# A change to a kernel

A Trainium2 kernel in raw Bass. Each change is traced through the code before it is run; then its result is given, and at the end why.

## The inputs

From the reference program:

~~~python
D_MODEL = 2048
BATCH = 1
SEQ = 256
DEPTH = 1
D_CONV = D_MODEL // 2
CONV_GROUPS = 16
CONV_WIDTH = 3
D_ATTN = D_MODEL - D_CONV
N_HEADS = 8
HEAD_DIM = D_ATTN // N_HEADS
D_MIX = D_CONV + D_ATTN
D_IN = 4 * D_CONV + 4 * D_ATTN
MOBA_BLOCK = 256
MOBA_TOPK = 3
Q_CHUNK = 64
EPS = 1e-6
CONV_WIDTH_2 = D_MODEL // 2
CONV_KERNEL = 31
SSM_WIDTH = D_MODEL // 2
SSM_GROUP = 16
SSM_GROUPS = SSM_WIDTH // SSM_GROUP
SSM_STATE = 64
N_BRANCHES = 2
IN_WIDTH = 2 * CONV_WIDTH_2 + SSM_WIDTH + N_BRANCHES * D_MODEL
PEER_HEADS = 8
PEER_KEYS = 128
PEER_EXPERTS = PEER_KEYS * PEER_KEYS
PEER_QDIM = 256
PEER_HALF = PEER_QDIM // 2
PEER_TOPK = 16
PEER_TOKEN_BLOCK = 128
RMS_EPS = 1e-6
LN_EPS = 1e-5
DT_MIN = 1e-3
DT_MAX = 1e-1
_drawn_inputs = setup_inputs
def setup_inputs(seed=0):
    out = dict(first_inputs(seed))
    for name, value in second_inputs(seed + 1).items():
        if name != "x":
            out[name + "_2"] = value
    return out
def setup_inputs(seed=0):
    import zlib
    import numpy as np
    out = dict(_drawn_inputs(seed))
    spreads = {}
    factors = {'norm_mix_2': 3.772,
     'b_gate_2': 26.162,
     'conv_b_dw_2': 13.373,
     'conv_ln_g_2': 13.105,
     'conv_ln_b_2': 24.348,
     'ssm_a_re_2': 64.0,
     'ssm_a_im_2': 19.653,
     'ssm_log_dt_2': 20.602,
     'ssm_b_re_2': 31.662,
     'ssm_b_im_2': 31.44,
     'ssm_c_re_2': 32.6,
     'ssm_c_im_2': 30.749,
     'norm_final_2': 20.167,
     'norm_ffn_2': 13.841}
    for name, (base, spread) in spreads.items():
        noise = np.random.default_rng([zlib.crc32(name.encode()), seed]).standard_normal(out[name].shape)
        drawn = base * np.exp(spread * noise) if base else spread * noise
        out[name] = __import__('jax').numpy.asarray(drawn.astype(out[name].dtype))
    for name, factor in factors.items():
        out[name] = (out[name] * factor).astype(out[name].dtype)
    return out
~~~

## The kernel

This version passes the check below. Parts that the changes do not touch are left out, as marked.

~~~python
from contextlib import ExitStack, contextmanager
import concourse.bass as bass
import concourse.mybir as mybir
F32 = mybir.dt.float32
F32R = mybir.dt.float32r
I32 = mybir.dt.int32
U32 = mybir.dt.uint32
BF16 = mybir.dt.bfloat16
ALU = mybir.AluOpType
ACT = mybir.ActivationFunctionType
AX_X = mybir.AxisListType.X
P = 128
T = 256
TT = T // P
D = 2048
KD = D // P
HALF = D // 2
KH = HALF // P
HEADS = 8
HEAD_DIM = P
EPS = 1e-6
LN_EPS = 1e-5
GROUPS, STATE, GCH = 64, 64, 16
PAIRS = GROUPS // 2
HPAIRS = PAIRS // 2
CHUNK = 16
CHUNKS = T // CHUNK
TAPS2 = 31
PEER_H, PEER_K, KEYS = 8, 16, 128
# ... lines 30 to 32 left out
PICKS = PEER_H * PEER_K
KU = 8
UG = D - KU * P
CV = 1024
VG = D - CV
CBANKS = CV // 512
PRELOADED = (2, 3, 4)
QUERY_RING = [t for t in range(16) if t not in PRELOADED]
RING = 3
U_AT = len(QUERY_RING)
PAIR_SLABS = KEYS // 2
V_AT = U_AT + PAIR_SLABS
QUARTERS, QKEYS = 4, KEYS // 4
CLAIM = PAIR_SLABS // QUARTERS
# ... lines 47 to 58 stand in the diff
U_USES = [ROW[:TT * PICKS].count(b) for b in range(ROWS)]
GROUP = 4
GROUPS_T = P // GROUP
CHUNK_T = 8
AHEAD, HELD = 6, 6
DRAIN_SLABS = 3
# ... lines 65 to 115 left out
C_GATE, C_CB, C_LNG, C_LNB, C_SKIP = 128, 160, 168, 176, 184
C_FINAL = 192
# ... lines 118 to 124 left out
class Chain:
    def __init__(self, eng, sem):
        self.eng, self.sem, self.n, self.base = eng, sem, 0, 0
# ... lines 128 to 130 left out
    def wait(self, but=0):
        self.eng.wait_ge(self.sem, self.base + (self.n - but))
    def do(self, ins):
        self.step(ins)
        self.wait()
    @contextmanager
    def loop(self, start, end, steps):
        before = self.n
# ... lines 139 to 143 left out
def build(nc, d):
    ctx = ExitStack()
    with ctx:
        def sb(name, shape, dt=F32):
            return ctx.enter_context(nc.sbuf_tensor(name, shape, dt))
        def sem(name):
            return ctx.enter_context(nc.semaphore(name))
# ... lines 151 to 167 left out
        ps = ctx.enter_context(nc.psum_tensor("ps", [P, 8, 512], F32))
# ... lines 169 to 191 left out
        eps_c, ln_eps_c = small[:, 0:1], small[:, 1:2]
        att_nmax, att_max, att_sum, att_rsum = small[:, 2:4], small[:, 4:6], small[:, 6:8], small[:, 8:10]
        out_parts, out_ss, out_sd, out_rs = small[:, 54:58], small[:, 10:12], small[:, 12:14], small[:, 14:16]
# ... lines 195 to 197 left out
        out_cols = small[:, 16:24].rearrange("p (t c) -> p t c", t=TT)
# ... lines 199 to 206 left out
        y_tok = norm_ws[:, 0:TT * VG].rearrange("p (a b) -> p a b", a=TT)
# ... lines 208 to 224 left out
        second_half = x_f[:, 3584:3840].bitcast(BF16)[:, 0:TT * PICKS]
# ... lines 226 to 238 left out
        gain_diag, gain_b = pairs_f[:, 4096:6144], pairs_f[:, 6144:8192]
        y_out = pairs_f[:, 8192:12288].rearrange("p (t n) -> p t n", t=TT)
        out_junk = pairs_f[:, 12288:16384]
        rows = [work[:, 2048 + 1024 * n:3072 + 1024 * n] for n in range(BASE_ROWS)] \
# ... lines 243 to 247 left out
        ps_v = ps[:, 0:TT * CBANKS, :].rearrange("p (t c) n -> p t c n", t=TT)
# ... lines 249 to 289 left out
        spread_abs, hot_ready = sem("spread_abs"), sem("hot_ready")
        chosen, chosen_summed = sem("chosen"), sem("chosen_summed")
        whole_turned, dots_ready, gelu_ready, w_ready, w_turned = (
            sem(n) for n in ("whole_turned", "dots_ready", "gelu_ready", "w_ready", "w_turned"))
        pair_ready, pair_done, pair_copied = sem("pair_ready"), sem("pair_done"), sem("pair_copied")
        gathered = [sem(f"gathered{n}") for n in range(ROWS)]
        row_free = [sem(f"row_free{n}") for n in range(ROWS)]
# ... lines 297 to 302 stand in the diff
        M_TOK, M_S = [M_B + 4, M_B + 5], []
        TOKENS = [(t, g) for t in range(TT) for g in range(KU // 4, 4)]
        def tokens_after(n):
            return (2, 3) if n == 3 else ()
        for n in range(16):
            for u in tokens_after(n):
                M_TOK.append(M_B + 4 + len(M_TOK) + len(M_S))
# ... lines 310 to 313 left out
        def _(sp):
            for g in range(4):
                sp.dma_start(x_t[:, 4 * g:4 * g + 4, :], d["x"][:, 4 * g:4 * g + 4, :]).then_inc(x_in[g], 16)
            w_in, w_out, w_in2, w_val, w_gate, w_cv, w_out2, w_q = (d[n] for n in (
                "w_in", "w_out", "w_in_2", "ssm_w_val_2", "ssm_w_gate_2", "conv_w_out_2", "w_out_2", "peer_w_q_2"))
            def load(w, slab, last_tile):
                at = len(slab_ends)
                if at >= NSLAB:
                    sp.wait_ge(proj_done, slab_ends[at - NSLAB])
                sp.dma_start(w_raw[:, at % NSLAB, :], w[slab]).then_inc(raw_landed[at % NSLAB], 16)
                slab_ends.append(last_tile)
            slab_ends = []
            for t in range(32):
                if t == NSLAB:
                    sp.dma_start(b_nat, d["ssm_b"]).then_inc(b_in, 16)
                load(w_in, 4 * KH + t, TILE_IN + t + 1)
            for part in (0, 2, 1, 3):
                for t in range(KH):
                    load(w_in, part * KH + t, TILE_IN + len(slab_ends) + 1)
            for t in range(16):
                load(w_out, t, TILE_OUT + t + 1)
                if t == 8:
                    sp.wait_ge(y_final, 1 + KH)
                    sp.dma_start(ct, d["ssm_c"]).then_inc(c_in, 16)
# ... lines 338 to 348 left out
            sp.wait_ge(merged, KD)
            sp.dma_start(subt, d["peer_sub_keys_2"]).then_inc(subk_in, 16)
            for t in range(4, 16):
                load(w_out2, t, TILE_OUT2 + t + 1)
                if t in (8, 10, 12):
                    n = (t - 8) // 2
                    sp.dma_start(w_q_early[n], w_q[PRELOADED[n]]).then_inc(q_landed[n], 16)
            def load_tail(n, src):
                sp.dma_start(w_raw[:, n % RING, :], src).then_inc(tail_landed[n % RING], 16)
            for n, t in enumerate(QUERY_RING):
                sp.wait_ge(proj_done, TILE_OUT2 + 13 + n if n < RING else TILE_WQ + QUERY_RING[n - RING] + 1)
                load_tail(n, w_q[t])
                if n == RING - 1:
                    sp.wait_ge(proj_freed, freed(TILE_OUT2 + 16))
                    sp.dma_start(d["x_kept"], x_f).then_inc(x_kept, 16)
            for s in range(PAIR_SLABS):
                if s < RING:
                    sp.wait_ge(proj_done, TILE_WQ + QUERY_RING[U_AT + s - RING] + 1)
                else:
                    sp.wait_ge(u_done, s - RING + 1)
                load_tail(U_AT + s, d["peer_u_dense"][s])
                if s in (24, 40):
                    t = (24, 40).index(s)
                    sp.wait_ge(second_ready, t + 1)
                    sp.dma_start(d["second_kept"][t], second_half[:, t * PICKS:(t + 1) * PICKS]).then_inc(second_kept, 16)
            for s in range(PAIR_SLABS):
                if s < RING:
                    sp.wait_ge(u_done, PAIR_SLABS + s - RING + 1)
                else:
                    sp.wait_ge(v_done, s - RING + 1)
                load_tail(V_AT + s, d["peer_v_dense"][s])
# ... lines 380 to 390 stand in the diff
            nc.gpsimd.memset(ident[:, :], 0.0).then_inc(consts_set, 1)
            nc.gpsimd.memset(ones[:, :], 1.0).then_inc(consts_ready, 1)
            pool.wait_ge(consts_set, 1)
            nc.gpsimd.affine_select(out=ident[:, :], in_=ident[:, :], compare_op=ALU.not_equal, fill=1.0, base=0,
                                    pattern=[[-1, P]], channel_multiplier=1).then_inc(consts_ready, 1)
            nc.gpsimd.memset(mask, 0.0).then_inc(mask_set, 1)
# ... lines 397 to 413 left out
            part_of = {first * PEER_K: n + 1 for n, (first, last) in enumerate(HEAD_PARTS)} \
                | {PICKS + first * PEER_K: len(HEAD_PARTS) + n + 1 for n, (first, last) in enumerate(LATE_PARTS)}
            for g in range(TT * PICKS):
                if g in part_of:
                    pool.wait_ge(picks_ready, part_of[g])
                b = ROW[g]
                if USES[g] > 0:
                    pool.wait_ge(row_free[b], USES[g])
                elif b < BASE_ROWS:
# ... lines 423 to 426 left out
            for g in range(TT * PICKS):
                s = TT * PICKS + g
                b = ROW[s]
                if USES[s] > 0:
                    pool.wait_ge(row_free[b], USES[s])
                if g < len(LATE_ORDER):
                    if b >= BASE_ROWS:
                        pool.wait_ge(u_done, PAIR_SLABS)
                    elif b in (2, 3):
                        pool.wait_ge(chosen, TT * GROUPS_T)
                    elif b in (4, 5):
# ... lines 438 to 442 left out
        def _(pe):
# ... lines 444 to 504 left out
            def out_product(t, order, ready):
# ... lines 506 to 509 left out
                for k in order:
                    pe.wait_ge(y_final, ready(k))
                    src = HC0 + k if k < KH else Q0 + k - KH
                    mm = nc.tensor.matmul(ps_p[:, t % PSLOTS, :], w[:, k, :], slot(src), start=(k == order[0]), stop=(k == order[-1]))
                mm.then_inc(proj_done, 1)
            def wide_pair(i, early, ready, place):
# ... lines 516 to 521 left out
                for first, last in ((0, early), (early, KD)):
                    for j, (t, high, low, out) in enumerate(parts):
# ... lines 524 to 526 left out
                        for k in range(first, last):
# ... lines 528 to 541 left out
            def sum_square(n, count, q0, r):
# ... lines 543 to 545 left out
                nc.tensor.matmul(ps_n[:, 0:T], ones[:, :], sq[:, n % SQ, :], start=(n == 0),
                                 stop=(n == count - 1), skip_group_check=True).then_inc(sq_summed, 1)
# ... lines 548 to 553 left out
            for n in [*range(0, 8, 2), *range(8, KD)]:
                if n < 8:
                    pe.wait_ge(x_paired, n // 2 + 1)
                elif n < 12:
# ... lines 558 to 595 left out
            for t in range(8):
                wide_product(split_in(56 + t))
                for n in range(4):
                    if t < 2:
                        sum_square(4 * t + n, KH, 16, 10)
                    elif t in (4, 5):
# ... lines 602 to 717 left out
            def first_head(t, n):
                cols = slice(t * P, (t + 1) * P)
# ... lines 720 to 733 left out
            def turn_keys(t):
# ... lines 735 to 737 left out
                cols = slice(t * PICKS, (t + 1) * PICKS)
                nc.tensor.transpose(ps_keys[:, 0:P], first_key[:, cols], ident[:, :])
                nc.tensor.transpose(ps_keys[:, P:2 * P], second_key[:, cols], ident[:, :]).then_inc(keys_turned, 1)
# ... lines 741 to 765 left out
            def turn_weights(t):
                pe.wait_ge(w_ready, t + 1)
                nc.tensor.transpose(ps_turn[:, 2 * P + t * P:2 * P + (t + 1) * P], pick_w[:, t * PICKS:(t + 1) * PICKS], ident[:, :]).then_inc(w_turned, 1)
# ... lines 769 to 851 left out
            for t in range(TT):
# ... lines 853 to 857 left out
                mm.then_inc(block_done, 1)
        @block.scalar
        def _(act):
# ... lines 861 to 871 left out
            def split_minus_high(n):
# ... lines 873 to 876 left out
                nc.scalar.activation(w_high[:, i % NHIGH, :], w_raw[:, s % NSLAB, :], ACT.Copy, scale=-1.0).then_inc(minus_high, 1)
# ... lines 878 to 880 left out
            def square(n, q0, src):
                if q0 + n >= SQ:
                    act.wait_ge(sq_summed, q0 if n < SQ else q0 + n - SQ + 1)
                nc.scalar.activation(sq[:, n % SQ, :], src, ACT.Square).then_inc(squared, 1)
            def root(r, q_end, width, eps=eps_c, summed=sq_summed):
# ... lines 886 to 888 left out
                nc.scalar.activation(sdev[:, 0:T], ps_n[:, 0:T], ACT.Sqrt, bias=eps, scale=1.0 / width).then_inc(rooted, 1)
# ... lines 890 to 896 left out
            for n in range(12):
# ... lines 898 to 901 left out
                nc.scalar.activation(sq[:, n % SQ, :], x_t[:, n, :], ACT.Square).then_inc(squared, 1 if n < 11 else 5)
# ... lines 903 to 914 left out
            def head_inputs(head):
                act.wait_ge(sq_summed, KD)
                nc.scalar.activation(sq[:, 0, :], slot(head + Q0), ACT.Square).then_inc(head_squared, 1)
                nc.scalar.activation(sq[:, 1, :], slot(head + K0), ACT.Square).then_inc(head_squared, 1)
                act_copy(att_v, slot(head + V0)).then_inc(v_copied, 1)
            def one_head(head):
                act.wait_ge(head_summed, head + 1)
                act.wait_ge(rstd_ready, head + 1)
                nc.scalar.activation(sdev, ps_n, ACT.Sqrt, bias=eps_c, scale=1.0 / HEAD_DIM).then_inc(rooted, 1)
# ... lines 924 to 928 left out
                for j, (lo, hi) in enumerate(((0, P), (P, 3 * P))):
                    act.wait_ge(nmax_ready, head + 1)
                    nc.scalar.activation(att_p[:, lo:hi], att_s[:, lo:hi], ACT.Exp, bias=att_nmax[:, j:j + 1],
                                         scale=HEAD_DIM ** -0.5, accum_out=att_sum[:, j:j + 1]).then_inc(exp_ready, 1)
# ... lines 933 to 973 left out
            for k in range(KD):
# ... lines 975 to 979 left out
                src, dst = (Q0 + k, KH + k) if k < KH else (HC0 + k - KH, k - KH)
                act_copy(o_high[:, dst, :], slot(src)).then_inc(o_high_ready, 1)
                if k == 2:
                    conv_gate(7)
            def out_squares(tile0, split0, q0, c0, gained_at, beside=None):
                for n in range(KD):
# ... lines 986 to 991 left out
                    nc.scalar.activation(gained_at(n), x_t[:, n, :], ACT.Copy, scale=params[:, c0 + n:c0 + n + 1]).then_inc(gained, 1)
                    if beside is not None:
                        beside(n)
            def ssm_matrices(n):
# ... lines 996 to 1000 left out
                elif n == 12:
                    act.wait_ge(c_in, 16)
                    c_im = ct[:, 1].rearrange("p a b -> p (a b)")
                    nc.scalar.activation(c_im, c_im, ACT.Copy, scale=-1.0).then_inc(c_signed, 1)
            out_squares(TILE_OUT, SPLIT_OUT, 32, C_MIX, lambda n: gained_in[:, n, :], ssm_matrices)
            root(12, 1, D, summed=acc_summed)
# ... lines 1007 to 1014 left out
            def skip_matrix(a):
                nc.scalar.activation(skip_diag[:, a % 4, :], ident[:, :], ACT.Copy, scale=params[:, C_SKIP + a:C_SKIP + a + 1]).then_inc(skip_ready, 1)
# ... lines 1017 to 1025 left out
            for t, (kind, n) in enumerate(BRANCH):
# ... lines 1027 to 1030 left out
                if t > 0:
                    read_out(TILE_IN2, t, slot(BRANCH_SLOT[kind] + n), ACT.Sigmoid if kind == "sig" else ACT.Copy)
                if t in (SPLIT_AT - 3, SPLIT_AT - 2):
                    split_high(SPLIT_BRANCH + t - SPLIT_AT + 3)
                elif t in (SPLIT_AT, SPLIT_AT + 1):
# ... lines 1036 to 1046 left out
            for t in range(32):
                dst = slot(GA0 + t) if t < KD else slot(gb(t - KD))
                read_out(TILE_GATE, t, dst, ACT.Sigmoid, bias=params[:, C_GATE + t:C_GATE + t + 1])
# ... lines 1050 to 1053 left out
                elif t == SSM_OUT + 1:
                    for a in range(4):
                        ssm_gelu(a)
                elif t == LN_MEAN:
                    act.wait_ge(centred, 1)
                    nc.scalar.activation(sdev[:, 0:T], ps_n[:, 0:T], ACT.Copy, scale=1.0 / HALF).then_inc(rooted, 1)
                elif t == LN_SQUARE:
                    act.wait_ge(centred, 2)
                    for k in range(KH):
                        nc.scalar.activation(slot(LNSQ0 + k), slot(CONV0 + k), ACT.Square).then_inc(squared, 1)
                elif t == LN_VAR:
                    root(14, 56, HALF, ln_eps_c)
                elif t == LN_OUT:
                    for k in range(KH):
                        act.wait_ge(ln_scaled, k + 1)
                        nc.scalar.activation(slot(CONV0 + k), slot(CONV0 + k), ACT.Silu,
                                             bias=params[:, C_LNB + k:C_LNB + k + 1]).then_inc(conv_act, 1)
            for t in range(16):
# ... lines 1072 to 1074 left out
                elif t < 8:
                    skip_matrix(t)
                elif t in (11, 13):
# ... lines 1078 to 1085 left out
            for t in range(32):
# ... lines 1087 to 1089 left out
                read_out(TILE_VG, t, slot(val(u) + m), ACT.Copy if m < 2 else ACT.Sigmoid)
# ... lines 1091 to 1101 left out
            nc.scalar.activation(token_sd, ps_n[:, 0:16], ACT.Sqrt, bias=eps_c, scale=1.0 / D).then_inc(rooted, 1)
            def token_scaled(dst, src, t):
                return nc.scalar.activation(dst, src, ACT.Copy, scale=token_rs[:, t:t + 1])
# ... lines 1105 to 1136 left out
            def softmax_exp(t):
                cols = slice(t * PICKS, (t + 1) * PICKS)
                act.wait_ge(best_ready, t + 1)
                nc.scalar.activation(gates[:, cols], gates[:, cols], ACT.Exp).then_inc(best_exp, 1)
            def keys_out(t):
                cols = slice(t * PICKS, (t + 1) * PICKS)
                act.wait_ge(keys_turned, t + 1)
                act_copy(first_t[:, cols], ps_keys[:, 0:P])
                act_copy(second_t[:, cols], ps_keys[:, P:2 * P]).then_inc(keys_copied, 1)
            def spread_second(c):
                src = d["second_kept"].rearrange("t p n -> (t p n)")[c * CHUNK_T * P:(c + 1) * CHUNK_T * P]
                act.dma_start(spread[:, c % 2, :], src.unsqueeze(0).broadcast_to([P, CHUNK_T * P])).then_inc(spread_in[c % 2], 16)
            def second_compared(c):
# ... lines 1150 to 1153 left out
                nc.scalar.activation(hot, spread[:, c % 2, :], ACT.Abs, bias=minus_key).then_inc(spread_abs, 1)
# ... lines 1155 to 1157 left out
                nc.scalar.activation(hot, hot, ACT.Relu, bias=one_c, scale=-1.0).then_inc(hot_ready, 1)
# ... lines 1159 to 1162 left out
            def dots_gelu(t):
                cols = slice(t * PICKS, (t + 1) * PICKS)
                act.wait_ge(dots_ready, t + 1)
                nc.scalar.activation(pick_w[:, cols], dots[:, cols], ACT.Gelu_apprx_tanh).then_inc(gelu_ready, 1)
            act.wait_ge(iota_ready, 3)
            for s in range(PAIR_SLABS):
                if s == 20:
                    softmax_exp(0)
                elif s == 28:
                    keys_out(0)
                elif s == 2 * CLAIM:
                    for b in range(BASE_ROWS, BASE_ROWS + EARLY_ROWS):
                        act.wait_ge(row_free[b], U_USES[b])
                elif s == 44:
                    softmax_exp(1)
                elif s == 45:
                    keys_out(1)
                elif s == 3 * CLAIM:
# ... lines 1181 to 1183 left out
                elif s == PAIR_SLABS - 2:
                    for b in (2, 3):
                        act.wait_ge(row_free[b], U_USES[b])
# ... lines 1187 to 1206 left out
            act.wait_ge(v_done, CLAIM + 1)
            for k in range(KD):
                nc.scalar.activation(gain_diag[:, k * P:(k + 1) * P], ident[:, :], ACT.Copy,
                                     scale=params[:, C_FINAL + k:C_FINAL + k + 1]).then_inc(gain_turned, 1)
            for c in range(4):
                act.wait_ge(gain_spread, c + 1)
# ... lines 1213 to 1229 stand in the diff
            v = nc.vector
            v.memset(eps_c, EPS).then_inc(eps_ready, 1)
            v.memset(ln_eps_c, LN_EPS).then_inc(eps_ready, 1)
            v.memset(ps_p, 0.0).then_inc(proj_freed, PSLOTS)
            v.memset(ps_o, 0.0).then_inc(out_ready, 1)
            def gain_input(g):
# ... lines 1236 to 1264 left out
            def invert_root(r):
                dve.wait_ge(rooted, r)
                v.reciprocal(rstd[:, 0:T], sdev[:, 0:T]).then_inc(rstd_ready, 1)
# ... lines 1268 to 1284 left out
            def scal(out, in0, s1, s2, op0, op1):
                own.do(v.tensor_scalar(out, in0, s1, s2, op0, op1))
            def stt(out, in0, s, in1, op0, op1):
                own.do(v.scalar_tensor_tensor(out=out, in0=in0, scalar=s, in1=in1, op0=op0, op1=op1))
            def tt(out, a, b, op):
                own.do(v.tensor_tensor(out, a, b, op))
# ... lines 1291 to 1361 left out
            own.do(v.reciprocal(t1, t0))
# ... lines 1363 to 1378 left out
            while n < CHUNK:
# ... lines 1380 to 1382 left out
                for c, (p, q, op) in enumerate(((by_re, by_im, ALU.subtract), (by_im, by_re, ALU.add))):
                    own.step(v.tensor_tensor(s0, re, p, ALU.mult))
                    own.do(v.tensor_tensor(s1, im, q, ALU.mult))
                    own.do(v.tensor_tensor(powers[:, c, n:2 * n, :], s0, s1, op))
# ... lines 1387 to 1391 left out
            own.do(v.memset(b_diag, 0.0))
# ... lines 1393 to 1395 left out
            for c, (p, q, op) in enumerate(((f_re, f_im, ALU.subtract), (f_im, f_re, ALU.add))):
                input_tile(LAM_AFTER + 4 + c)
                own.step(v.tensor_tensor(pw3, b_nat[:, 0, :, :], p, ALU.mult))
                own.do(v.tensor_tensor(pw4, b_nat[:, 1, :, :], q, ALU.mult))
                for s in range(2):
                    half = slice(s * STATE, (s + 1) * STATE)
# ... lines 1402 to 1406 left out
            def conv_tap(tap):
                lag = 2 - tap
                for n in range(KH):
# ... lines 1410 to 1413 left out
                    else:
                        ins = v.scalar_tensor_tensor(out=y[:, lag:T], in0=u[:, 0:T - lag], scalar=w, in1=y[:, lag:T],
# ... lines 1416 to 1419 left out
            for head in range(HEADS):
                input_tile(24 + 4 * head + 1)
                dve.wait_ge(rooted, head + 2)
                v.reciprocal(rstd, sdev).then_inc(rstd_ready, 1)
# ... lines 1424 to 1432 left out
                own.do(v.tensor_tensor(att_s, ps_s, mask, ALU.add))
                own.step(v.tensor_reduce(att_max[:, 0:1], att_s[:, 0:P], AX_X, ALU.max))
                own.do(v.tensor_reduce(att_max[:, 1:2], att_s[:, P:3 * P], AX_X, ALU.max))
# ... lines 1436 to 1438 left out
                own.do(v.reciprocal(att_rsum, att_sum))
# ... lines 1440 to 1443 left out
                if head == HEADS - 2:
                    dve.wait_ge(proj_freed, freed(BG0))
                    own.do(v.tensor_tensor(slot(CG0, KH), slot(CG0, KH), slot(HC0, KH), ALU.mult))
# ... lines 1447 to 1480 left out
            for k in range(KD):
                src, dst = (Q0 + k, KH + k) if k < KH else (HC0 + k - KH, k - KH)
                dve.wait_ge(o_high_ready, KD + k + 1)
                v.tensor_tensor(o_low[:, dst, :], slot(src), o_high[:, dst, :], ALU.subtract).then_inc(o_low_ready, 1)
# ... lines 1485 to 1506 left out
            def operand_low(count, src, dst):
                dve.wait_ge(o_high_ready, count)
                v.tensor_tensor(o_low[:, dst, :], src, o_high[:, dst, :], ALU.subtract).then_inc(o_low_ready, 1)
# ... lines 1510 to 1513 left out
            def scan(half):
                dve.wait_ge(bu_freed, 16 * (half + 1))
                pairs = slice(HPAIRS * half, HPAIRS * half + HPAIRS)
                def rotate(here, source, j, width):
                    by_re, by_im = (prod[n][:, 0:2 * HPAIRS * width].rearrange("p (c r k) -> p c r k", c=2, r=HPAIRS) for n in range(2))
                    part = lambda c: source[:, c].unsqueeze(1).broadcast_to([P, 2, HPAIRS, width])
                    power = lambda table: table[:, :, j, pairs].unsqueeze(3).broadcast_to([P, 2, HPAIRS, width])
                    own.wait()
                    own.step(v.tensor_tensor(by_re, part(0), power(powers), ALU.mult))
                    own.step(v.tensor_tensor(by_im, part(1), power(crossed), ALU.mult))
# ... lines 1524 to 1531 left out
                last = xs[:, CHUNK - 1]
                for k in range(1, CHUNKS):
                    rotate(last[:, :, :, k:k + 1], last[:, :, :, k - 1:k], CHUNK - 1, 1)
                for j in range(CHUNK - 1):
                    rotate(xs[:, j, :, :, 1:CHUNKS], last[:, :, :, 0:CHUNKS - 1], j, CHUNKS - 1)
# ... lines 1537 to 1541 left out
            def conv(first, count, low, lags, base=SPLIT_GATE):
                for n in range(first, first + count):
                    dve.wait_ge(proj_freed, freed(TILE_IN2 + BRANCH.index(("sig", n)) + 1))
                    own.step(v.tensor_tensor(slot(GLU0 + n), slot(GLU0 + n), slot(SIG0 + n), ALU.mult))
                for lag in range(TAPS2):
                    for n in range(first, first + count):
                        own.wait(count - 1)
# ... lines 1549 to 1558 left out
            def centre():
                dve.wait_ge(rooted, 13)
                acc = slots[:, CONV0:CONV0 + KH, :]
                own.do(v.tensor_tensor(acc, acc, sdev[:, 0:T].unsqueeze(1).broadcast_to([P, KH, T]), ALU.subtract))
                v.tensor_copy(small[:, 46:47], small[:, 0:1]).then_inc(centred, 1)
                v.tensor_copy(small[:, 47:48], small[:, 0:1]).then_inc(rstd_ready, 1)
            def scale_conv():
                dve.wait_ge(rooted, 14)
                v.reciprocal(ln_rstd, sdev[:, 0:T]).then_inc(rstd_ready, 1)
# ... lines 1568 to 1576 left out
            def beside_scan(j):
                if j == 5:
                    centre()
                elif j == 10:
                    scale_conv()
                elif j in LOW_STEPS:
                    split_low(SPLIT_GATE + 19 + LOW_STEPS.index(j))
            def gate_values(u):
                dve.wait_ge(proj_freed, freed(TILE_VG + 4 * u + 4))
                own.do(v.tensor_tensor(slot(val(u), 2), slot(val(u), 2), slot(val(u) + 2, 2), ALU.mult))
# ... lines 1587 to 1626 left out
            v.reciprocal(token_rs, token_sd.rearrange("p (t c) -> p t c", t=TT)[:, :, 0]).then_inc(rstd_ready, 1)
            s4 = tk_s.rearrange("p (h c k) -> p h c k", h=PEER_H, c=2)
            def best16(src, val, idx):
                n = range(len(src))
                for half in range(2):
                    at = slice(8 * half, 8 * half + 8)
                    for m in n:
                        own.step(v.max(val[m][:, at], src[m]))
                    own.wait()
                    for m in n:
                        own.step(v.max_index(idx[m][:, at], val[m][:, at], src[m]))
                    if half == 0:
                        for m in n:
                            own.step(v.match_replace(src[m], val[m][:, at], src[m], -3.0e38))
                    own.wait()
            def head_picks(t, h):
# ... lines 1643 to 1651 left out
                own.do(v.tensor_tensor(tk_cand.rearrange("p (a b) -> p a b", a=16),
# ... lines 1653 to 1655 left out
            def experts(t, first, last):
                own.wait()
                dve.wait_ge(iota_ready, 1)
                n, at = (last - first) * PEER_K, slice(first * PEER_K, last * PEER_K)
                keys = slice(first * 2 * PEER_K, last * 2 * PEER_K)
                own.step(v.tensor_scalar(tk_hi[:, at], tk_pos[:, at], 4, None, ALU.logical_shift_right))
                own.step(v.tensor_scalar(tk_lo[:, at], tk_pos[:, at], 15, None, ALU.bitwise_and))
                own.do(v.tensor_copy(tk_if[:, keys], tk_iu[:, keys]))
                own.step(v.tensor_copy(tk_hif[:, at], tk_hi[:, at]))
                own.do(v.tensor_copy(tk_lof[:, at], tk_lo[:, at]))
                i4 = tk_if[:, keys].rearrange("p (h c k) -> p h c k", h=last - first, c=2)
                hot = onehot[:, 0:n * 16].rearrange("p (n a) -> p n a", a=16)
                hot4 = onehot[:, 0:n * 16].rearrange("p (h k a) -> p h k a", h=last - first, k=PEER_K)
                e1, e2 = (key[:, t * PICKS + first * PEER_K:t * PICKS + last * PEER_K] for key in (first_key, second_key))
                for c, (pos, e) in enumerate(((tk_hif, e1), (tk_lof, e2))):
                    own.do(v.tensor_tensor(hot, pos[:, at].unsqueeze(2).broadcast_to([P, n, 16]),
                                           iota16.unsqueeze(1).broadcast_to([P, n, 16]), ALU.is_equal))
                    own.do(v.tensor_tensor(hot4, hot4, i4[:, :, c, :].unsqueeze(2).broadcast_to([P, last - first, PEER_K, 16]), ALU.mult))
                    own.do(v.tensor_reduce(e, hot, AX_X, ALU.add))
                ids = picks[:, t * P + first * PEER_K:t * P + last * PEER_K]
                ins = v.scalar_tensor_tensor(out=ids, in0=e1, scalar=float(KEYS), in1=e2, op0=ALU.mult, op1=ALU.add)
                ins.then_inc(picks_ready, 1)
            def less_best(t):
                cols = slice(t * PICKS, (t + 1) * PICKS)
                own.wait()
                v.tensor_copy(second_half[:, cols], second_key[:, cols]).then_inc(second_ready, 1)
                g = gates[:, cols].rearrange("p (h k) -> p h k", h=PEER_H)
                best = tk_best.rearrange("p (h k) -> p h k", h=PEER_H)
                v.tensor_tensor(g, best, best[:, :, 0:1].broadcast_to([P, PEER_H, PEER_K]), ALU.subtract).then_inc(best_ready, 1)
            def softmax(t):
                g = gates[:, t * PICKS:(t + 1) * PICKS].rearrange("p (h k) -> p h k", h=PEER_H)
                dve.wait_ge(best_exp, t + 1)
                own.do(v.tensor_reduce(head_sum, g, AX_X, ALU.add))
                own.do(v.reciprocal(head_rs, head_sum))
                own.do(v.tensor_tensor(g, g, head_rs.unsqueeze(2).broadcast_to([P, PEER_H, PEER_K]), ALU.mult))
            def dot_row(g):
                b = ROW[g]
                dve.wait_ge(gathered[b], 16 * (USES[g] + 1))
                v.scalar_tensor_tensor(out=rows[b], in0=rows[b], scalar=1.0, in1=h_tok[:, g // PICKS, :], op0=ALU.mult,
                                       op1=ALU.mult, accum_out=dots[:, g:g + 1]).then_inc(row_free[b], 1)
            def choose(g):
                dve.wait_ge(chosen, g + 1)
                for a in range(GROUP):
                    tok = GROUP * g + a
                    picked = ps[:, g % 4, a * P:(a + 1) * P]
                    ins = v.scalar_tensor_tensor(out=picked, in0=iota_key, scalar=first_t[:, tok:tok + 1], in1=picked, op0=ALU.is_equal,
                                                 op1=ALU.mult, accum_out=whole_t[:, tok:tok + 1])
                ins.then_inc(chosen_summed, 1)
            def sum_dots(t):
                cols = slice(t * PICKS, (t + 1) * PICKS)
                dve.wait_ge(whole_turned, t + 1)
                v.scalar_tensor_tensor(out=dots[:, cols], in0=ps_turn[:, t * P:(t + 1) * P], scalar=token_rs[:, t:t + 1], in1=dots[:, cols],
                                       op0=ALU.mult, op1=ALU.add).then_inc(dots_ready, 1)
            def weigh(t):
                cols = slice(t * PICKS, (t + 1) * PICKS)
                dve.wait_ge(gelu_ready, t + 1)
                v.tensor_tensor(pick_w[:, cols], pick_w[:, cols], gates[:, cols], ALU.mult).then_inc(w_ready, 1)
            def weights_out(t):
                dve.wait_ge(w_turned, t + 1)
                own.do(v.tensor_copy(weight_t[:, t * P:(t + 1) * P], ps_turn[:, 2 * P + t * P:2 * P + (t + 1) * P]))
# ... lines 1716 to 1723 left out
            def add_row(g):
                s = TT * PICKS + g
                b, t = ROW[s], g // PICKS
                dve.wait_ge(gathered[b], 16 * (USES[s] + 1))
                if g % PICKS == 0:
                    v.tensor_scalar(y_tok[:, t, :], rows[b], pick_w[:, g:g + 1], None, ALU.mult).then_inc(row_free[b], 1)
                else:
                    v.scalar_tensor_tensor(out=y_tok[:, t, :], in0=rows[b], scalar=pick_w[:, g:g + 1], in1=y_tok[:, t, :],
                                           op0=ALU.mult, op1=ALU.add).then_inc(row_free[b], 1)
                dve.wait_ge(row_free[b], USES[s] + 1)
# ... lines 1734 to 1750 stand in the diff
            head_picks(0, 0)
            experts(0, 0, 1)
            dve.wait_ge(misc_freed, M_TOK[1] + 1)
            row_dots(0, 7)
            head_picks(0, 1)
            experts(0, 1, 2)
            row_dots(7, 19)
            head_picks(0, 2)
            experts(0, 2, 3)
            row_dots(19, 31)
# ... lines 1761 to 1763 left out
            row_dots(31, 44)
# ... lines 1765 to 1768 left out
            for h in range(8):
                row_dots(44 + 8 * h, 52 + 8 * h)
# ... lines 1771 to 1773 left out
                if h == 3:
                    experts(1, 0, 4)
            experts(1, 4, 8)
            less_best(1)
            dve.wait_ge(misc_freed, M_TOK[3] + 1)
            row_dots(108, 160)
# ... lines 1780 to 1791 stand in the diff
            weigh(0)
            for g in range(GROUPS_T + 3, GROUPS_T + AHEAD - 1):
                choose(g)
            weights_out(0)
            choose(GROUPS_T + AHEAD - 1)
            for g in range(GROUPS_T):
                if g == GROUPS_T - HELD + 1:
                    sum_dots(1)
                elif g == GROUPS_T - 3:
                    weigh(1)
                elif g == GROUPS_T - 1:
                    weights_out(1)
                place(g)
                if g > 0 and g - 1 + AHEAD < GROUPS_T:
                    choose(GROUPS_T + g - 1 + AHEAD)
            for g in range(GROUPS_T, TT * GROUPS_T):
# ... lines 1808 to 1820 stand in the diff
    kts = w.shape[0] // P
    n = SLAB // kts
    return w.reshape(kts, P, w.shape[1] // n, n).transpose(2, 1, 0, 3).reshape(-1, P, SLAB)
def table_parts(u, v):
    u_dense = u[:, 0:KU * P].reshape(PAIR_SLABS, 2, P, KU, P).transpose(0, 4, 1, 3, 2).reshape(PAIR_SLABS, P, 2 * KU * P)
    v_dense = v[:, 0:CV].reshape(PAIR_SLABS, 2, P, CV).transpose(0, 2, 1, 3).reshape(PAIR_SLABS, P, 2 * CV)
    return {"peer_u_dense": u_dense, "peer_v_dense": v_dense, "peer_u_rows": u[:, KU * P:], "peer_v_rows": v[:, CV:]}
def by_partition(a):
    return a.reshape(-1, P).T
def turned(inputs, np):
# ... lines 1831 to 1844 left out
    for n, name in enumerate(("ssm_c_re_2", "ssm_c_im_2")):
        part = inputs[name][0].reshape(KH, KH, GCH, STATE)
        for g in range(KH):
            c[STATE * (g % 2):STATE * (g % 2) + STATE, n, :, GCH * g:GCH * g + GCH] = part[:, g].transpose(2, 0, 1)
    return {"x": inputs["x"][0].T.reshape(KD, P, T).transpose(1, 0, 2), "params": params, "ssm_rates": rates, "ssm_b": b, "ssm_c": c,
            "peer_sub_keys_2": inputs["peer_sub_keys_2"][0].transpose(3, 0, 1, 2).reshape(P, 16, KEYS)}
def kernel(**inputs):
# ... lines 1852 to 1863 left out
    aps["out"] = nc.dram_tensor("out_y", (1, T, D), F32, kind="ExternalOutput").ap()
    aps["x_kept"] = nc.dram_tensor("x_kept", (P, KD * T), F32, kind="Internal").ap()
    aps["second_kept"] = nc.dram_tensor("second_kept", (TT, P, PICKS), BF16, kind="Internal").ap()
# ... lines 1867 to 1869 left out
~~~

## The check

Each version is built for the chip and then run in the instruction-level simulator with its race detector on. The run must end, and the outputs must be finite and agree with the reference within bounds. A version can fail by a data race, a semaphore race, a deadlock, NaN or inf, wrong values, a read of memory that it has not written, or a refusal by the build. The simulator fills memory that was never written with NaN and refuses most reads of bytes that still belong to an earlier tile.

## Change 1, to the kernel above

~~~diff
--- before.py
+++ after.py
@@ -47,12 +47,18 @@
 BASE_ROWS, EARLY_ROWS, MORE_ROWS = 6, 4, 2
 ROWS = BASE_ROWS + EARLY_ROWS + MORE_ROWS
 EARLY_COUNT = 100
-LATE_ORDER = (0, 1, 10, 11, 2, 3, 4, 5)
+FIRST_ORDER = (6, 7, 8, 9, 0, 1, 2, 3, 4, 5)
+LAST_ORDER = (4, 5, 0, 1)
+LAST_ROWS = 8
+LAST_AT = TT * PICKS - LAST_ROWS
+LATE_ORDER = (10, 11, 0, 1, 2, 3, 4, 5)
 def row_of(s):
     if s < EARLY_COUNT:
-        return s % (BASE_ROWS + EARLY_ROWS)
+        return FIRST_ORDER[s % len(FIRST_ORDER)]
+    if s < LAST_AT:
+        return (s - EARLY_COUNT) % BASE_ROWS
     if s < TT * PICKS:
-        return (s - EARLY_COUNT) % BASE_ROWS
+        return LAST_ORDER[(s - LAST_AT) % len(LAST_ORDER)]
     return LATE_ORDER[(s - TT * PICKS) % len(LATE_ORDER)]
 ROW = [row_of(s) for s in range(2 * TT * PICKS)]
 USES = [ROW[:s].count(ROW[s]) for s in range(len(ROW))]
@@ -297,6 +303,7 @@
         block_done, x_turned, x_added = sem("block_done"), sem("x_turned"), sem("x_added")
         y_ready, out_squared, out_added, out_rooted, normed, stored = (
             sem(n) for n in ("y_ready", "out_squared", "out_added", "out_rooted", "normed", "stored"))
+        half_squared, gain_applied, rs_ready, scaled = (sem(n) for n in ("half_squared", "gain_applied", "rs_ready", "scaled"))
         def freed(n):
             return n + PSLOTS
         M_B = 0
@@ -380,11 +387,17 @@
                 if s == CLAIM + RING:
                     sp.wait_ge(x_kept, 16)
                     sp.dma_start(pairs_f[:, 0:4096], d["x_kept"]).then_inc(x_back_in, 16)
-            for t in range(TT):
-                for part in range(4):
-                    cols = slice(part * 512, (part + 1) * 512)
-                    sp.wait_ge(normed, 4 * t + part + 1)
-                    sp.dma_start(d["out"][0, t * P:(t + 1) * P, cols], y_out[:, t, cols]).then_inc(stored, 16)
+            def store(t, part):
+                cols = slice(part * 512, (part + 1) * 512)
+                sp.dma_start(d["out"][0, t * P:(t + 1) * P, cols], y_out[:, t, cols]).then_inc(stored, 16)
+            for part in range(4):
+                sp.wait_ge(normed, part + 1)
+                store(0, part)
+            for n in range(2):
+                sp.wait_ge(scaled, n + 1)
+                store(1, n)
+                sp.wait_ge(normed, 4 + n + 1)
+                store(1, CBANKS + n)
             sp.wait_ge(stored, 16 * 4 * TT)
         @block.gpsimd
         def _(pool):
@@ -1213,17 +1226,27 @@
                 act_copy(gain_b[:, c * 512:(c + 1) * 512], ps[:, 4 + c, :]).then_inc(gain_ready, 1)
             nc.scalar.activation(small[:, 52:53], eps_c, ACT.Sqrt)
             act.wait_ge(v_done, 2 * CLAIM)
-            for t in range(TT):
-                act.wait_ge(y_ready, t + 1)
-                nc.scalar.activation(out_junk[:, t * 1024:t * 1024 + VG], y_tok[:, t, :], ACT.Square,
-                                     accum_out=out_cols[:, t, CBANKS:CBANKS + 1]).then_inc(out_squared, 1)
+            act.wait_ge(y_ready, 1)
+            nc.scalar.activation(out_junk[:, 0:VG], y_tok[:, 0, :], ACT.Square, accum_out=out_cols[:, 0, CBANKS:CBANKS + 1]).then_inc(out_squared, 1)
             for t in range(TT):
                 act.wait_ge(block_done, t + 1)
                 for c in range(CBANKS):
                     nc.scalar.activation(out_junk[:, 2048 + 1024 * t + 512 * c:2560 + 1024 * t + 512 * c], ps_v[:, t, c, :], ACT.Square,
                                          accum_out=out_cols[:, t, c:c + 1]).then_inc(out_squared, 1)
-                act.wait_ge(out_added, t + 1)
-                nc.scalar.activation(out_sd[:, t:t + 1], out_ss[:, t:t + 1], ACT.Sqrt, bias=eps_c, scale=1.0 / D).then_inc(out_rooted, 1)
+                if t == 0:
+                    act.wait_ge(out_added, 1)
+                    nc.scalar.activation(out_sd[:, 0:1], out_ss[:, 0:1], ACT.Sqrt, bias=eps_c, scale=1.0 / D).then_inc(out_rooted, 1)
+            last = 2 * TT * PICKS - 1
+            act.wait_ge(row_free[ROW[last]], USES[last] + 1)
+            nc.scalar.activation(out_junk[:, 1024:1536], y_tok[:, 1, 0:512], ACT.Square,
+                                 accum_out=out_cols[:, 1, CBANKS:CBANKS + 1]).then_inc(out_squared, 1)
+            act.wait_ge(out_added, 2)
+            nc.scalar.activation(out_sd[:, 1:2], out_ss[:, 1:2], ACT.Sqrt, bias=eps_c, scale=1.0 / D).then_inc(out_rooted, 1)
+            act.wait_ge(gain_applied, 1)
+            act.wait_ge(rs_ready, 1)
+            for c in range(CBANKS):
+                cols = slice(c * 512, (c + 1) * 512)
+                nc.scalar.activation(y_out[:, 1, cols], y_out[:, 1, cols], ACT.Copy, scale=out_rs[:, 1:2]).then_inc(scaled, 1)
         @block.vector
         def _(dve):
             own = Chain(dve, dve_step)
@@ -1734,17 +1757,34 @@
             def add_residual_rows(t):
                 dve.wait_ge(x_turned, t + 1)
                 v.tensor_tensor(y_tok[:, t, :], y_tok[:, t, :], ps_x[:, t, 0:VG], ALU.add).then_inc(y_ready, 1)
-            def finish(t):
-                dve.wait_ge(out_squared, TT + CBANKS * (t + 1))
-                v.tensor_reduce(out_ss[:, t:t + 1], out_cols[:, t, 0:CBANKS + 1], AX_X, ALU.add).then_inc(out_added, 1)
-                dve.wait_ge(out_rooted, t + 1)
-                own.do(v.reciprocal(out_rs[:, t:t + 1], out_sd[:, t:t + 1]))
+            def normed_part(t, part):
+                cols = slice(part * 512, (part + 1) * 512)
+                src = ps_v[:, t, part, :] if part < CBANKS else y_tok[:, t, part * 512 - CV:part * 512 - CV + 512]
+                v.scalar_tensor_tensor(out=y_out[:, t, cols], in0=src, scalar=out_rs[:, t:t + 1],
+                                       in1=gain_b[:, cols], op0=ALU.mult, op1=ALU.mult).then_inc(normed, 1)
+            def first_squares():
+                dve.wait_ge(out_squared, 1 + CBANKS)
+                v.tensor_reduce(out_ss[:, 0:1], out_cols[:, 0, 0:CBANKS + 1], AX_X, ALU.add).then_inc(out_added, 1)
+            def first_finish():
+                dve.wait_ge(out_rooted, 1)
+                own.do(v.reciprocal(out_rs[:, 0:1], out_sd[:, 0:1]))
                 dve.wait_ge(gain_ready, 4)
                 for part in range(4):
-                    cols = slice(part * 512, (part + 1) * 512)
-                    src = ps_v[:, t, part, :] if part < CBANKS else y_tok[:, t, part * 512 - CV:part * 512 - CV + 512]
-                    v.scalar_tensor_tensor(out=y_out[:, t, cols], in0=src, scalar=out_rs[:, t:t + 1],
-                                           in1=gain_b[:, cols], op0=ALU.mult, op1=ALU.mult).then_inc(normed, 1)
+                    normed_part(0, part)
+            def apply_gain():
+                dve.wait_ge(block_done, 2)
+                v.tensor_tensor(y_out[:, 1, 0:CV], ps_v[:, 1, :, :].rearrange("p c n -> p (c n)"), gain_b[:, 0:CV], ALU.mult).then_inc(gain_applied, 1)
+            def last_finish():
+                v.scalar_tensor_tensor(out=out_junk[:, 1536:2048], in0=y_tok[:, 1, 512:VG], scalar=1.0, in1=y_tok[:, 1, 512:VG], op0=ALU.mult,
+                                       op1=ALU.mult, accum_out=out_cols[:, 1, CBANKS + 1:CBANKS + 2]).then_inc(half_squared, 1)
+                dve.wait_ge(half_squared, 1)
+                dve.wait_ge(out_squared, 1 + 2 * CBANKS + 1)
+                v.tensor_reduce(out_ss[:, 1:2], out_cols[:, 1, 0:CBANKS + 2], AX_X, ALU.add).then_inc(out_added, 1)
+                dve.wait_ge(out_rooted, 2)
+                v.reciprocal(out_rs[:, 1:2], out_sd[:, 1:2]).then_inc(rs_ready, 1)
+                dve.wait_ge(rs_ready, 1)
+                for part in range(CBANKS, 4):
+                    normed_part(1, part)
             def row_dots(first, last):
                 for g in range(first, last):
                     dot_row(g)
@@ -1780,12 +1820,16 @@
             softmax(0)
             row_dots(160, 240)
             softmax(1)
-            row_dots(240, TT * PICKS)
+            row_dots(240, LAST_AT)
             dve.wait_ge(keys_copied, TT)
-            for g in range(TT * PICKS - len(set(ROW[TT * PICKS - BASE_ROWS:TT * PICKS])), TT * PICKS):
-                dve.wait_ge(row_free[ROW[g]], U_USES[ROW[g]])
+            for b in range(BASE_ROWS):
+                dve.wait_ge(row_free[b], ROW[:LAST_AT].count(b))
             for g in range(GROUPS_T + 1):
                 choose(g)
+                if g % 2 == 1 and g // 2 < LAST_ROWS:
+                    dot_row(LAST_AT + g // 2)
+            for b in LAST_ORDER:
+                dve.wait_ge(row_free[b], U_USES[b])
             sum_dots(0)
             for g in range(GROUPS_T + 1, GROUPS_T + 3):
                 choose(g)
@@ -1808,13 +1852,17 @@
                 place(g)
             for g in range(TT * PICKS):
                 add_row(g)
-                if g == PICKS + 64:
-                    add_residual_rows(0)
-                    dve.wait_ge(y_ready, 1)
-            add_residual_rows(1)
-            dve.wait_ge(y_ready, 2)
-            for t in range(TT):
-                finish(t)
+                if g in (PICKS + 64, PICKS + 72):
+                    t = (g - PICKS) // 72
+                    add_residual_rows(t)
+                    dve.wait_ge(y_ready, t + 1)
+                elif g == PICKS + 112:
+                    first_squares()
+                elif g == PICKS + 116:
+                    first_finish()
+                elif g == PICKS + 120:
+                    apply_gain()
+            last_finish()
 _DIRECT = ["w_in", "w_out", "w_in_2", "conv_w_out_2", "ssm_w_val_2", "ssm_w_gate_2", "w_out_2", "peer_w_q_2"]
 _IN_SLABS = ("w_in", "w_out", "w_in_2", "conv_w_out_2", "ssm_w_val_2", "ssm_w_gate_2", "w_out_2", "peer_w_q_2")
 def in_slabs(w):
~~~

### Trace

1. The hunks in order.
- Row tables: `FIRST_ORDER`, `LAST_ORDER`, `LAST_AT` = 248 and a reordered `LATE_ORDER` change `ROW`, `USES`, `U_USES`.
- Four new semaphores: `half_squared`, `gain_applied`, `rs_ready`, `scaled`.
- SP stores: tile 0 on `normed` 1..4, tile 1 on `scaled` 1, 2 and `normed` 5, 6.
- ACT tail: new order of squares, a square of `y_tok[:, 1, 0:512]`, an in-place scale of `y_out[:, 1]`.
- DVE: `finish` split into five functions; new `out_cols[:, 1, 3]`, `out_junk[:, 1536:2048]`.
- DVE: dot rows 248..255 moved among the `choose` calls; `row_free` waits rewritten.
- DVE: both residual adds and the tile 0 finish moved into the `add_row` loop.

2. Use counts. s < 100 gives each of rows 0..9 ten uses. s = 100..247 is 148 = 24·6 + 4 uses: rows 0..3 get 25, rows 4, 5 get 24. s = 248..255 is 4, 5, 0, 1, 4, 5, 0, 1. `U_USES` is 37, 37, 35, 35, 36, 36 for rows 0..5, 10 for rows 6..9: sum 216 + 40 = 256. The waits `ROW[:LAST_AT].count(b)` are 35, 35, 35, 35, 34, 34, all reached by `row_dots(240, 248)`. The later waits on rows 4, 5, 0, 1 (36, 36, 37, 37) follow dot rows issued at g = 1, 3, .., 15, so `sum_dots(0)` and `sum_dots(1)` see finished `dots`.

3. First gathers. g = 0..3 now use rows 6..9 with `USES` 0 and `b >= BASE_ROWS`, so only `picks_ready` guards them. Before, rows 6..9 were first written at g = 6..9. If the first head part covers 16 picks, the same `picks_ready` value guarded them, and rows 0..5 keep their `elif b < BASE_ROWS` branch. That branch body and `HEAD_PARTS` are left out.

4. Can the delayed dot rows deadlock? `choose(g)` waits `chosen`, fed by PE after ACT's slab loop. ACT waits `row_free[2]`, `row_free[3]` for 35 at slab 62; rows 2, 3 are absent from `LAST_ORDER`, so 35 is reached before the first `choose`. Rows 6..9 reach 10 by g = 99. The waits at `s == 3 * CLAIM` are left out. Gather 252 waits `row_free[4]` 35, given by dot 248 at g = 1; dot 252 runs at g = 9. In the late gathers, rows 10, 11 wait `u_done` 64 first, then row 0 waits `row_free[0]` 37, given at g = 13. No printed cycle arises.

5. Residual index. g = 192 gives t = 64 // 72 = 0; g = 200 gives t = 72 // 72 = 1. `y_tok[:, 1]` is first written at g = 128 by `tensor_scalar`, so the add at 200 lands on a partial sum and later rows add on. `add_row(200)` ends with its `row_free` wait, and `dve.wait_ge(y_ready, 2)` precedes `add_row(201)`. `x_turned` 2 comes from PE lines that are left out; PE does not read `y_tok` in the printed code, and the `v_done` chain it follows depends on `place`, which DVE issued earlier.

6. `out_squared` counts, in ACT order: y_tok 0 gives 1, `ps_v` t = 0 gives 2, 3, t = 1 gives 4, 5, the last half gives 6. `first_squares` waits 1 + 2 = 3 and reduces columns 0..2, all written. `last_finish` waits 1 + 4 + 1 = 6 and `half_squared` 1, then reduces columns 0..3 of tile 1. `out_cols` is 8 wide over 2 tiles, so column 3 exists; DVE writes it before the read. The halves 0:512 and 512:1024 cover `VG`. The junk ranges 0:1024, 1024:1536, 1536:2048, 2048:4096 are disjoint.

7. ACT's last square. `last` = 511, `ROW[511]` = `LATE_ORDER[255 % 8]` = 5, `USES` = 36 + 31 = 67, so the wait is 68, given by `add_row(255)`. The DVE square follows `dve.wait_ge(row_free[5], 68)`. Both only read `y_tok`, as do `normed_part(1, 2)` and `(1, 3)`.

8. Stores. `normed` is 1..4 from `first_finish`, 5 and 6 from parts 2, 3 of tile 1; SP waits 4 + n + 1 = 5, 6 before `store(1, 2 + n)`. `scaled` 1, 2 precede `store(1, 0)`, `store(1, 1)`. ACT's scale waits `gain_applied` and `rs_ready`. Eight stores give 128. `gain_b` in `apply_gain` is covered by the `gain_ready` 4 wait at g = 244.

9. `apply_gain` operand. `ps_v[:, 1, :, :]` is banks 2 and 3; `c n` merge because the bank stride is 512 elements. The Trainium skill, Advanced Engine Details and Errata, states that trn2 can read several PSUM banks in one instruction. One PSUM input only. Legal.

10. `apply_gain` against ACT on banks 2, 3. ACT runs `act.wait_ge(block_done, 2)`, then squares `ps_v[:, 1, 0, :]` (bank 2) and `ps_v[:, 1, 1, :]` (bank 3), raising `out_squared` to 4 and 5. DVE at g = 248 runs `dve.wait_ge(block_done, 2)` and reads the same banks on all 128 partitions. Does anything order the two? DVE's waits before that point include `out_squared` 3 (tile 0 squares only), `out_rooted` 1 (the Sqrt issued before the t = 1 squares), `gain_ready` 4, the `x_turned` and `y_ready` waits, the `gathered` and `row_free` waits. None follows count 4 or 5; the wait for 6 comes only in `last_finish`. ACT waits on nothing from `apply_gain` until after those squares. The removed `finish(1)` had `out_squared` ≥ 2 + 4 = 6 before its PSUM reads; that wait went with it. The Trainium skill, PSUM — Partial Sum Buffer, states that a ScalarE read and a VectorE read on one bank and quadrant collide, reads against reads included, and return wrong data. Both are released by the same `block_done` value, so the pair is unordered.

11. The tile 0 counterpart. `normed_part(0, 0)` and `(0, 1)` read banks 0, 1 after `out_squared` 3; ACT has finished those banks and moves to 2, 3. That one is ordered. `ps_x` is defined in lines left out, so its banks at g = 200 cannot be traced.

12. Weighing. Counts, coverage and stores agree, and no printed deadlock or build refusal appears. The one fault shown is step 10: ACT and DVE read PSUM banks 2 and 3 with no ordering on any schedule. The remaining doubt is whether the detector reports a read against a read by order or only by overlap in time. The forecast is a PSUM bank conflict.

Verdict before the run: it fails with a data race (chance of passing: 25 in 100).

### Result

The version failed with a data race.

~~~text
PsumBankConflict: PSUM bank conflict (core 0): DVE READ(ps) and the earlier Activation READ(ps) both use PSUM bank 2, partitions 0-31, and nothing orders them: the earlier instruction is Activation instruction #939 and engine DVE is only synchronized with Activation instructions through #938.
Prior Instruction I-15052 : ACT Activation wait:S[block_done]>=2 out=[dt.float32@pairs_set+15360:[[32768, 128], [1, 512]], dt.float32@small_set+20:[[64, 128], [1, 1]]] in=[dt.float32@ps_set+1024:[[4096, 128], [1, 512]], 0, 1, 0] func=ActivationFunctionType.Square  update:S[out_squared]++1
Current Instruction I-20254 : DVE TensorTensor wait:S[block_done]>=2 out=[dt.float32@pairs_set+10240:[[32768, 128], [1, 1024]]] in=[dt.float32@ps_set+1024:[[4096, 128], [1, 1024]], dt.float32@pairs_set+6144:[[32768, 128], [1, 1024]]] op=AluOpType.mult  update:S[gain_applied]++1
~~~

## Trying a fix

Step 10 already found this fault. Activation #939 is ACT's Square of `ps_v[:, 1, 0, :]` in bank 2, and DVE, synchronized through #938, runs `apply_gain` on `block_done` 2 alone. The repair must order it after both tile 1 squares, at `out_squared` 5.

~~~diff
--- before.py
+++ after.py
@@ -1774,4 +1774,5 @@
             def apply_gain():
                 dve.wait_ge(block_done, 2)
+                dve.wait_ge(out_squared, 1 + 2 * CBANKS)
                 v.tensor_tensor(y_out[:, 1, 0:CV], ps_v[:, 1, :, :].rearrange("p c n -> p (c n)"), gain_b[:, 0:CV], ALU.mult).then_inc(gain_applied, 1)
             def last_finish():
~~~

Count 5 follows ACT's squares of banks 2 and 3, so both reads precede the multiply. ACT needs only `out_added` 1, given at g = 240, and `block_done` 2 to reach it, so no cycle arises. The sixth increment follows `add_row(255)`, hence the wait. What remains is a hidden fault in the tail after g = 248 or in left-out lines, such as the banks of `ps_x`; the printed counts of `scaled`, `normed` and `rs_ready` agree. Chance of passing: 87 in 100.

The patched version passed the check.

The run confirms that DVE's wait for `out_squared` 5 orders both reads, and no hidden fault showed; the patched version was not run on a chip. It is a cure: the multiply can no longer overlap the tile 1 squares, and its bank 2 half also waits for the bank 3 square. The kept `block_done` wait is implied. "ACT needs only" leaves out waits such as `y_ready` 1; that one is given at g = 192, before the multiply, and the run showed no deadlock.

## Why change 1 failed

The rule comes from the Trainium skill, PSUM — Partial Sum Buffer: two engines on one bank and quadrant collide, reads against reads included. In the passing kernel, `finish(1)` read these banks only after `out_squared` ≥ 2 + 2 · 2 = 6, past both squares. A chip would be harmed when the two reads overlap in time: the same page reports `PSUM_COLLISION` and wrong data for colliding readers (not run).

The trace in hindsight. Step 10 decided it, with the right pair, banks and removed wait. Step 1 is false in a detail: it says that both residual adds moved into the `add_row` loop, but the removed lines show the add for tile 0 already there at `g == PICKS + 64`, so only the add for tile 1 moved in; the verdict does not rest on it. The doubt of step 12 is settled: the message objects that nothing orders the two reads and speaks of no overlap in time. Steps 3, 4, 5 and 11 rested on left-out lines (`HEAD_PARTS`, the waits at `3 * CLAIM`, `x_turned`, the banks of `ps_x`). The patched version adds one wait and leaves those places alone, and they raised no failure in the simulator. The trace named no second fault.

To carry over. When a PSUM access is moved or loses a wait, list every access by another engine to the same bank and quadrant, reads as well as writes, and check that some chain of waits on completions still orders each pair, in either direction. A wait on the producer's semaphore alone does not order two readers.
